# A change to a kernel

A Trainium2 kernel in Tile. Each change is traced through the code before it is run; then its result is given, and at the end why.

## The inputs

From the reference program:

~~~python
D_MODEL = 1024
BATCH = 1
SEQ = 1024
DEPTH = 1
GRID_W = 64
CTX_LEN = 256
N_HEADS = 8
QK_NOPE_DIM = 64
QK_ROPE_DIM = 32
V_HEAD_DIM = 64
Q_LORA_RANK = 256
KV_LORA_RANK = 128
ATTN_WIDTH = N_HEADS * V_HEAD_DIM
MLA_IN_WIDTH = Q_LORA_RANK + KV_LORA_RANK + QK_ROPE_DIM
ROPE_BASE = 10000.0
SOFTMAX_SCALE = (QK_NOPE_DIM + QK_ROPE_DIM) ** -0.5
Q_BLOCK = 128
SSM_WIDTH = D_MODEL - ATTN_WIDTH
SSM_GROUP = 16
N_SSM_GROUPS = SSM_WIDTH // SSM_GROUP
SSM_STATE = 64
DT_MIN = 0.001
DT_MAX = 0.1
IN_PROJ_WIDTH = MLA_IN_WIDTH + SSM_WIDTH
MIX_WIDTH = ATTN_WIDTH + SSM_WIDTH
N_EXPERT_GROUPS = 4
EXPERTS_PER_GROUP = 8
N_EXPERTS = N_EXPERT_GROUPS * EXPERTS_PER_GROUP
EXPERT_TOP_K = 2
D_FF_EXPERT = 256
ALPHA = (2 * DEPTH) ** 0.25
BETA = (8 * DEPTH) ** -0.25
EPS = 1e-6
kernel_name = "hymba_mla_s5_hmoe_deepnorm_dit"
_first_inputs = setup_inputs
_narrow_inputs = setup_inputs
~~~

The reference program's inputs, by name, type and shape:

~~~text
x: float32 [1, 1024, 1024]
c: float32 [1, 1024]
ctx: float32 [1, 256, 1024]
c_ctx: float32 [1024]
w_ada: float32 [1, 1024, 6144]
b_ada: float32 [1, 6144]
w_in: float32 [1, 1024, 928]
q_norm_g: float32 [1, 256]
kv_norm_g: float32 [1, 128]
w_uq: float32 [1, 256, 768]
w_ukv: float32 [1, 128, 1024]
ssm_a_re: float32 [1, 2, 32, 64]
ssm_a_im: float32 [1, 2, 32, 64]
ssm_log_dt: float32 [1, 2, 32]
ssm_b_re: float32 [1, 2, 32, 64, 16]
ssm_b_im: float32 [1, 2, 32, 64, 16]
ssm_c_re: float32 [1, 2, 32, 16, 64]
ssm_c_im: float32 [1, 2, 32, 16, 64]
ssm_d: float32 [1, 512]
w_glu: float32 [1, 512, 512]
b_glu: float32 [1, 512]
gn_attn_g: float32 [1, 512]
gn_ssm_g: float32 [1, 512]
w_o: float32 [1, 1024, 1024]
ln1_g: float32 [1, 1024]
ln1_b: float32 [1, 1024]
w_router_group: float32 [1, 1024, 4]
b_router_group: float32 [1, 4]
w_router_expert: float32 [1, 1024, 32]
b_router_expert: float32 [1, 32]
w_exp_gate: float32 [1, 32, 1024, 256]
w_exp_up: float32 [1, 32, 1024, 256]
w_exp_down: float32 [1, 32, 256, 1024]
ln2_g: float32 [1, 1024]
ln2_b: float32 [1, 1024]
~~~

## The kernel

This version passes the check below. Parts that the changes do not touch are left out, as marked.

~~~python
import math
from contextlib import ExitStack
import numpy as np
import concourse.bass as bass
import concourse.tile as tile
from concourse import mybir
F32 = mybir.dt.float32
F32R = mybir.dt.float32r
BF = mybir.dt.bfloat16
I32 = mybir.dt.int32
AF = mybir.ActivationFunctionType
OP = mybir.AluOpType
AX = mybir.AxisListType
D = 1024
NT = 1024
NC = 256
H = 8
NOPE, ROPE, VD = 64, 32, 64
G, P, HG = 32, 64, 16
T = 8
NE = 32
FF = 256
ALPHA = 2.0 ** 0.25
EPS = 1e-6
SCALE = (NOPE + ROPE) ** -0.5
GRID_W = 64
AGE = 6
SLOT, LIVE = 32, 1 << 40
NZR = 4096
RES1, RESA, RESB, RESC = 3, 3, 4, 0
NPA, NRS = 9, 9
NRAW, NSP, NRAW2, NHG = 8, 1, 31, 3
NOV = 1
RG = ((0, 3), (3, 8))
NZ5 = 24 * 1024
NQ = 4
RO = 1
class Mem:
    def __init__(self, base, n):
        self.base, self.n = base, n
        self.tensors, self.live, self.names = {}, {}, {}
        self.t = 1
        self.at = np.zeros(n // 32, np.int64)
    def alloc(self, n, name="", end=False):
        m = (n + 31) // 32
        w = np.lib.stride_tricks.sliding_window_view(self.at, m).max(1)
        ok = np.flatnonzero(w < LIVE)
        if not len(ok):
            raise MemoryError(f"{name} {n}: live " + str(sorted((s, self.names[s], v) for s, v in self.live.items())))
        if end:
            s = ok[-1]
        else:
            c = ok[ok % SLOT == 0] if m % SLOT == 0 else ok[[not self._breaks(i, m) for i in ok]]
            if m % SLOT:
                c = c[w[c] <= self.t - AGE]
            c = c if len(c) else ok
            s = c[np.argmin(w[c])]
        self.at[s:s + m] = LIVE
        s = int(s) * 32
        self.live[s] = m * 32
        self.names[s] = name
        return s
    def _breaks(self, i, m):
        return any((self.at[k * SLOT:(k + 1) * SLOT] < LIVE).all() for k in range(i // SLOT, (i + m - 1) // SLOT + 1)
                   if (k + 1) * SLOT <= len(self.at))
    def tensor(self, nc, s, n, dt):
        k = (self.base + 4 * s, n, dt)
        if k not in self.tensors:
            self.tensors[k] = nc.alloc_sbuf_tensor_at(f"m{k[0]}_{n}_{'r' if dt is F32R else 'f'}", [128, n], dt,
                                                      offset=k[0])
        return self.tensors[k][:]
    def zone(self, n, name="", end=False):
        s = self.alloc(n, name, end)
        z = Mem(self.base + 4 * s, n)
        z.tensors, z.s = self.tensors, s
        return z
    def drop(self, z):
        assert not z.live, z.names
        self.free(z.s)
    def room(self):
        k = len(self.at) // SLOT
        return int((self.at[:k * SLOT].reshape(k, SLOT).max(1) < LIVE).sum())
    def free(self, s):
        self.t += 1
        n = self.live.pop(s)
        self.at[s // 32:(s + n) // 32] = self.t
class Buf:
    def __init__(self, nc, mem, shape, name="", end=False):
        self.nc, self.mem, self.shape = nc, mem, shape
        self.n = int(np.prod(shape))
        self.s = mem.alloc(self.n, name, end)
    def _view(self, dt):
        v = self.mem.tensor(self.nc, self.s, self.n, dt)
        if len(self.shape) > 1:
            names = "abcdef"[:len(self.shape)]
            v = v.rearrange(f"p ({' '.join(names)}) -> p {' '.join(names)}",
                            **{c: k for c, k in zip(names[1:], self.shape[1:])})
        return v
    @property
    def f(self):
        return self._view(F32)
    @property
    def r(self):
        return self._view(F32R)
    @property
    def g(self):
        return self._view(F32R).bitcast(F32)
    def free(self):
        self.mem.free(self.s)
def layout(x, c, ctx, c_ctx, w_ada, b_ada, w_in, q_norm_g, kv_norm_g, w_uq, w_ukv,
           ssm_a_re, ssm_a_im, ssm_log_dt, ssm_b_re, ssm_b_im, ssm_c_re, ssm_c_im, ssm_d,
           w_glu, b_glu, gn_attn_g, gn_ssm_g, w_o, ln1_g, ln1_b,
           w_router_group, b_router_group, w_router_expert, b_router_expert,
           w_exp_gate, w_exp_up, w_exp_down, ln2_g, ln2_b):
    f = np.float32
    a = {}
    xs = np.asarray(x)[0]
    cs = np.asarray(ctx)[0]
    a["xT"] = xs.reshape(128, T, D).transpose(2, 1, 0).reshape(8, 128, NT).transpose(1, 0, 2)
    a["cT"] = cs.reshape(32, T, D).transpose(2, 1, 0).reshape(8, 128, NC).transpose(1, 0, 2)
    a["xn"] = xs.reshape(128, T, D)
    cc = np.stack([np.asarray(c)[0], np.asarray(c_ctx)], -1)
    a["cc"] = cc.reshape(8, 128, 2).transpose(1, 0, 2)
    oa = np.concatenate([np.arange(512 * j, 512 * j + 512) for j in (0, 2, 1, 3)] + [np.arange(2 * D, 6 * D)])
    a["wada"] = np.asarray(w_ada)[0][:, oa].reshape(8, 128, 6 * D)
    ba = np.zeros((3, 4, 32, 512), f)
    bb = np.asarray(b_ada)[0][oa].reshape(3, 4, 512)
    ba[:, :, 0] = bb
    ba[:, :, 1] = bb
    a["bada"] = ba.reshape(3, 128, 512)
    w = np.asarray(w_in)[0]
    z = np.zeros((D, 64), f)
    rp = w[:, 384:416]
    a["win"] = np.concatenate([w[:, 416:], w[:, :384], z, rp, rp[:, 16:], rp[:, :16]], 1)\
        .reshape(8, 128, 4, 256).transpose(2, 1, 0, 3)
    wq = np.asarray(w_uq)[0].reshape(256, H, 96)
    a["wuq"] = np.concatenate([wq, wq[:, :, 80:96], wq[:, :, 64:80]], 2).reshape(2, 128, D)
    wk = np.asarray(w_ukv)[0].reshape(128, H, 128)
    a["wukv"] = np.concatenate([wk[:, :, :64].reshape(128, 512), wk[:, :, 64:].reshape(128, 512)], 1)
    t = (np.arange(128)[None, :] * T + np.arange(T)[:, None]).reshape(-1)
    inv = (np.float32(10000.0) ** (-np.arange(0, 16, 2, dtype=f) / f(16))).astype(f)
    ang = np.concatenate([(t // GRID_W).astype(f)[:, None] * inv, (t % GRID_W).astype(f)[:, None] * inv], -1)
    ang = np.concatenate([ang, ang], -1).astype(f)
    sg = np.concatenate([-np.ones(16, f), np.ones(16, f)])
    a["rope"] = np.concatenate([np.ones((64, NT), f), np.cos(ang).T, (np.sin(ang) * sg).T], 0).astype(f)
    def dp(v):
        v = np.asarray(v)[0]
        return v.transpose(0, 2, 1).reshape(128, G)
    ld = np.broadcast_to(np.asarray(ssm_log_dt)[0][:, None, :], (2, P, G)).reshape(128, G)
    a["s5p"] = np.stack([dp(ssm_a_re), dp(ssm_a_im), ld], 1)
    br, bi = (np.asarray(v)[0].transpose(0, 2, 1, 3).reshape(128, G, HG) for v in (ssm_b_re, ssm_b_im))
    cr, ci = (np.asarray(v)[0].transpose(0, 3, 1, 2).reshape(128, G, HG) for v in (ssm_c_re, ssm_c_im))
    a["s5b"] = np.stack([br, bi, cr, ci], 1)
    dd = np.zeros((4, 32, 8), f)
    dd[:, :HG] = np.asarray(ssm_d)[0].reshape(8, 4, HG).transpose(1, 2, 0)
    ga = np.asarray(gn_attn_g)[0].reshape(H, VD).T
    a["cols"] = np.concatenate([
        np.concatenate([ga, ga], 0),
        np.asarray(gn_ssm_g)[0].reshape(4, 128).T,
        np.asarray(b_glu)[0].reshape(4, 128).T,
        np.asarray(q_norm_g)[0].reshape(2, 128).T,
        np.asarray(kv_norm_g)[0].reshape(1, 128).T,
        dd.reshape(128, 8)], 1)
    a["wglu"] = np.asarray(w_glu)[0].reshape(4, 128, 512)
    a["wo"] = np.asarray(w_o)[0].reshape(8, 128, D)
    a["lnv"] = np.stack([np.asarray(v)[0] for v in (ln1_g, ln1_b, ln2_g, ln2_b)])
    a["wr"] = np.concatenate([np.asarray(w_router_group)[0], np.asarray(w_router_expert)[0]], 1).reshape(8, 128, 36)
    a["br"] = np.concatenate([np.asarray(b_router_group)[0], np.asarray(b_router_expert)[0]])[None]
    gu = np.concatenate([np.asarray(w_exp_gate)[0], np.asarray(w_exp_up)[0]], -1)
    a["wx"] = np.concatenate([gu.reshape(NE, 8, 128, 2 * FF).transpose(0, 2, 1, 3).reshape(NE, 128, 16 * FF),
                              np.asarray(w_exp_down)[0].reshape(NE, 2, 128, D).transpose(0, 2, 1, 3)
                              .reshape(NE, 128, 2 * D)], -1)
    i16 = np.zeros((4, 32, 16), f)
    i16[:, :16] = np.eye(16, dtype=f)
    pi = np.arange(128, dtype=f)
    a["cst"] = np.concatenate([
        np.eye(128, dtype=f),
        (pi[:, None] < pi[None, :]).astype(f),
        np.broadcast_to(pi[None, :], (128, 128)),
        i16.reshape(128, 16),
        np.broadcast_to(np.arange(32, dtype=f)[None], (128, 32)),
        pi[:, None]], 1)
    return {k: np.ascontiguousarray(v, dtype=f) for k, v in a.items()}
def body(ctx, tc, a, out, dump=None, stop=99):
    nc = tc.nc
    V, A, Gp, PE, SP = nc.vector, nc.scalar, nc.gpsimd, nc.tensor, nc.sync
    ctx.enter_context(tc.manual_schedule(engines={mybir.EngineType.SP}))
    base = (nc.sbuf_base + 127) // 128 * 128
    NW = (nc.sbuf_usable_end - base) // 512 * 128
    nc.alloc_sbuf_tensor("arena", [128, NW + (base - nc.sbuf_base + 3) // 4], F32)
    pp = ctx.enter_context(tc.tile_pool(name="pp", bufs=1, space=bass.MemoryType.PSUM))
    dr = ctx.enter_context(tc.tile_pool(name="dr", bufs=1, space=bass.MemoryType.DRAM))
    mem = Mem(base, NW)
    ps = pp.tile([128, 8, 512], F32, name="ps")
    def buf(*shape, name="", end=False, zone=None):
        return Buf(nc, zone or mem, shape, name, end)
    if dump is None:
        def dump(*_):
            pass
    class Ring:
        def __init__(self, items):
            self.items, self.i = items, -1
        def __call__(self):
            self.i += 1
            return self.items[self.i % len(self.items)]
    def cp(o, i, scale=1.0):
        A.activation(o, i, AF.Copy, scale=scale)
    def tt(o, x, y, op, e=None):
        (e or V).tensor_tensor(o, x, y, op=op)
    def split(lo_r, raw, hi_r, hi_f):
        cp(hi_r, raw)
        tt(lo_r, raw, hi_f, OP.subtract)
    def mm3(o, lh, ll, rh, rl, start, stop_):
        PE.matmul(o, lh, rh, start=start, stop=False)
        PE.matmul(o, lh, rl, start=False, stop=False)
        PE.matmul(o, ll, rh, start=False, stop=stop_)
    cst = buf(128 * 3 + 16 + 32 + 1, name="cst", end=True)
    SP.dma_start(cst.f, a["cst"])
    ident, tri, slot, i16, e32, pidx = (cst.f[:, 0:128], cst.f[:, 128:256], cst.f[:, 256:384],
                                        cst.f[:, 384:400], cst.f[:, 400:432], cst.f[:, 432:433])
    cols = buf(27, name="cols", end=True)
    SP.dma_start(cols.f, a["cols"])
    ga_c, gs_c, bg_c, qg_c, kg_c, d_c = (cols.f[:, 0:8], cols.f[:, 8:12], cols.f[:, 12:16],
                                         cols.f[:, 16:18], cols.f[:, 18:19], cols.f[:, 19:27])
    misc = buf(1, name="misc", end=True)
    V.memset(misc.f, -0.5)
    mhalf = misc.f
    ones = buf(128, name="ones", end=True)
    V.memset(ones.f, 1.0)
    def powmh(o, i):
        Gp.tensor_tensor(o, i, mhalf.to_broadcast(list(i.shape)), op=OP.pow)
    Ud = dr.tile([T, 512, 192], F32, name="Ud")
    Kd = dr.tile([HG, G, 240], F32, name="Kd")
    Rd = dr.tile([128, G, 2, 128], F32, name="Rd")
    Gd = dr.tile([T, 512, 128], F32, name="Gd")
    Wid = dr.tile([128, G, 2, 128], F32, name="Wid")
    Hd = dr.tile([NT, D], F32, name="Hd")
    Yd = dr.tile([2 * NT, D], F32, name="Yd")
    class later_on:
        def __init__(self, n):
            self.n = n
        def __enter__(self):
            self.p = tc.cur_priority
            tc.cur_priority = self.p + self.n
        def __exit__(self, *_):
            tc.cur_priority = self.p
    a8 = rS = None
    z5 = mem.zone(NZ5, "z5")
    def s5_setup():
# ... lines 250 to 290 left out
        def cmul(o, x, y, n):
            yr, yi = (y[:, i][:, None, :].to_broadcast([128, n, G]) for i in range(2))
            w = buf(n, G, name="cm", zone=z5)
            for ri, (p, q, op) in enumerate(((yr, yi, OP.subtract), (yi, yr, OP.add))):
                tt(o[:, :, ri], x[:, :, 0], p, OP.mult)
                tt(w.f, x[:, :, 1], q, OP.mult)
                tt(o[:, :, ri], o[:, :, ri], w.f, op)
            w.free()
# ... lines 299 to 326 left out
        def put(n):
            for _ in range(n):
                d, w = st.pop(0)
                SP.dma_start(d, w.f if len(w.shape) == 3 else w.f[:, :, :, 0:8].rearrange("p g r j h -> p g r (j h)"))
                w.free()
        Ke = buf(8, 15, HG, name="Ke", zone=z5)
        V.memset(ps[:, 4, 0:480], 0.0)
        for gc in range(8):
# ... lines 335 to 357 left out
            R = buf(4, 2, 9, HG, name="R", zone=z5)
# ... lines 359 to 427 left out
    def load_win(q):
        for kk in range(2):
            win[q, kk] = lo, hi = buf(4, 256, name="win_lo"), buf(4, 256, name="win_hi")
            SP.dma_start(lo.f, a["win"][q, :, 4 * kk:4 * kk + 4])
    def split_win(q):
        for kk in range(2):
            lo, hi = win[q, kk]
            split(lo.r, lo.f, hi.r, hi.g)
# ... lines 436 to 440 left out
    def load_x(i, k0=0, k1=8):
        nm, o, n, st = blocks[i]
        m = 1024 // n
        for k in range(k0, k1, m):
            xl, xh = buf(m, n, name="x_lo"), buf(m, n, name="x_hi")
            SP.dma_start(xl.f, a[nm][:, k:k + m, o:o + n])
            for z in range(m):
                xb[i, k + z] = (xl, xh, z)
    def split_x(i, ks):
        nm, o, n, st = blocks[i]
        for k in ks:
            xl, xh, z = xb[i, k]
            V.tensor_scalar(xl.f[:, z], xl.f[:, z], scx.f[:, k, st:st + 1], shx.f[:, k, st:st + 1],
                            op0=OP.mult, op1=OP.add)
            if z == 1024 // n - 1:
                split(xl.r, xl.f, xh.r, xh.g)
    def rms_rows(psb, n, width):
        t, r, w = (buf(n, name="rms") for _ in range(3))
        V.tensor_scalar(t.f, psb, 1.0 / width, EPS, op0=OP.mult, op1=OP.add)
        A.activation(r.f, t.f, AF.Sqrt)
        V.reciprocal(r.f, r.f)
        tt(w.f, r.f, r.f, OP.mult)
        tt(w.f, w.f, t.f, OP.mult)
        V.tensor_scalar(w.f, w.f, -0.5, 1.5, op0=OP.mult, op1=OP.add)
        tt(r.f, r.f, w.f, OP.mult)
        t.free(), w.free()
        return r
    def accum(i, ft, b, ks):
        n = blocks[i][2]
        for k in ks:
            wl, wh = win[ft // 2, k // 4]
            xl, xh, z = xb[i, k]
            s = slice(ft % 2 * 128, ft % 2 * 128 + 128)
            mm3(ps[:, b, :n], wh.r[:, k % 4, s], wl.r[:, k % 4, s], xh.r[:, z], xl.r[:, z], k == 0, k == 7)
# ... lines 475 to 530 left out
    s5 = s5_setup()
    next(s5)
    ada_half(0)
    load_x(0)
# ... lines 535 to 537 left out
    split_win(0)
    next(s5)
    ada_half(1)
    next(s5)
    split_win(1)
    split_x(0, range(4, 8))
# ... lines 544 to 554 left out
    for ft in range(4):
        finish(0, ft, bs[ft])
    next(s5)
    split_x(1, range(8))
    for ft in range(4):
        b = rA()
        accum(1, ft, b, range(8))
        finish(1, ft, b)
        next(s5)
    for _ in s5:
        pass
# ... lines 566 to 577 left out
    def free_x(i):
        for k in range(8):
            if xb[i, k][2] == 0:
                xb[i, k][0].free(), xb[i, k][1].free()
# ... lines 582 to 598 left out
    for ft in range(8):
# ... lines 600 to 605 left out
        if ft % 2:
            for kk in range(2):
                for w_ in win.pop((ft // 2, kk)):
                    w_.free()
        if ft == 3:
            U = buf(G, 192, name="U", end=True)
# ... lines 612 to 625 left out
    def Wn(n):
        return Wc.f[:, n] if n < 32 else Wl.f[:, n - 32]
# ... lines 628 to 662 left out
    NK = (NT + NC) // 128
    v = buf(NK, 512, name="v", end=True)
    ring2 = Ring([(0, 1), (2, 3), (4, 5)])
    NB = 2
# ... lines 667 to 677 left out
    def flat(d):
        return ps[:, d[0]:d[0] + 2, :].rearrange("p a n -> p (a n)")
    def ck(o, n):
        lo, hi = ckn[o // 512]
        return hi.r[:, o % 512:o % 512 + n], lo.r[:, o % 512:o % 512 + n]
    class Head:
        def __init__(self, h):
            self.h, self.i, self.p = h, h % NB, {}
            self.hs = slice(h * 64, h * 64 + 64)
    def values(kt):
        mm3(ps[:, 6, :], *ck(kt * 128, 128), wkv_h.r[:, 512:], wkv_l.r[:, 512:], True, True)
        cp(v.f[:, kt], ps[:, 6, :])
    def keys(a_):
        d, i = ring2(), a_.i
        for hf in range(2):
            mm3(ps[0:64, d[hf], :], wkv_h.r[:, a_.hs], wkv_l.r[:, a_.hs], *ck(hf * 512, 512), True, True)
        p = flat(d)[0:64]
        cp(kh[i].r[0:64, 0:NT], p)
        tt(kl[i].r[0:64, 0:NT], p, kh[i].g[0:64, 0:NT], OP.subtract)
    def keys_c(a_):
        b, i = ring2()[0], a_.i
        p = ps[0:64, b, 0:NC]
        mm3(p, wkv_h.r[:, a_.hs], wkv_l.r[:, a_.hs], *ck(NT, NC), True, True)
        cp(kh[i].r[0:64, NT:], p)
        tt(kl[i].r[0:64, NT:], p, kh[i].g[0:64, NT:], OP.subtract)
    def queries(a_):
        d = a_.d = ring2()
        for hf in range(2):
            for k in range(2):
                w_ = slice(a_.h * 128, a_.h * 128 + 128)
                lo, hi = cqn[k][hf]
                mm3(ps[:, d[hf], :], wuq_h[k].r[:, w_], wuq_l[k].r[:, w_], hi.r, lo.r, k == 0, k == 1)
    def turned(a_):
        a_.ql = buf(NT, name="ql")
        tt(a_.ql.f, flat(a_.d), rope.f, OP.mult)
    def rotate(a_):
        x = a_.ql
        t = buf(NT, name="qrot")
        cp(t.f[64:96], x.f[96:128])
        tt(x.f[64:96], x.f[64:96], t.f[64:96], OP.add)
        t.free()
    def parts(a_):
        a_.qh = buf(NT, name="qh")
        x, xh = a_.ql, a_.qh
        cp(xh.r[0:96], x.f[0:96])
        tt(x.r[0:96], x.f[0:96], xh.g[0:96], OP.subtract)
    def peak(a_, q):
        if q == 0:
            a_.mx = buf(2, 8, name="mx")
        d = ring2()
        for hf in range(2):
            PE.matmul(ps[:, d[hf], :], a_.qh.r[0:96, q * 128:(q + 1) * 128],
                      kh[a_.i].r[0:96, hf * 512:hf * 512 + 512], start=True, stop=True)
        V.reduce_max(a_.mx.f[:, 0, q:q + 1], flat(d), axis=AX.X)
    def peak_c(a_, q):
        d = ring2()
        for j in range(4):
            PE.matmul(ps[:, d[j // 2], j % 2 * 256:j % 2 * 256 + 256], a_.qh.r[0:96, (q + j) * 128:(q + j + 1) * 128],
                      kh[a_.i].r[0:96, NT:], start=True, stop=True)
        V.reduce_max(a_.mx.f[:, 1, q:q + 4], ps[:, d[0]:d[0] + 2, :].rearrange("p a (b n) -> p (a b) n", b=2),
                     axis=AX.X)
    def peak_all(a_):
        tt(a_.mx.r[:, 0], a_.mx.f[:, 0], a_.mx.f[:, 1], OP.max)
    def peak_row(a_):
        mx, d = a_.mx, ring2()
        for q in range(8):
            PE.matmul(ps[0:1, d[q // 4], (q % 4) * 128:(q % 4) * 128 + 128], mx.r[:, 0, q:q + 1], identr.r,
                      start=True, stop=True)
        cp(a_.qh.r[96:97], flat(d)[0:1], scale=-1.0)
        mx.free()
    def scores(a_, kt):
        i, xh, x = a_.i, a_.qh, a_.ql
        ks = slice(kt * 128, (kt + 1) * 128)
        d = ring2()
        for hf in range(2):
            o, q_ = ps[:, d[hf], :], slice(hf * 512, hf * 512 + 512)
            PE.matmul(o, kh[i].r[0:97, ks], xh.r[0:97, q_], start=True, stop=False)
            PE.matmul(o, kh[i].r[0:96, ks], x.r[0:96, q_], start=False, stop=False)
            PE.matmul(o, kl[i].r[0:96, ks], xh.r[0:96, q_], start=False, stop=True)
        p = a_.p[kt] = buf(NT, name="P")
        A.activation(p.f, flat(d), AF.Exp, scale=SCALE)
# ... lines 759 to 775 left out
    def sums(a_):
        a_.sm = buf(2, 128, name="sm")
        for j in range(4):
            PE.matmul(ps[32 * j:32 * j + 32, 7, 0:256], ones.f[:, 0:32], a_.acc.f[:, j * 256:j * 256 + 256],
                      start=True, stop=True)
        a_.acc.free()
        cp(a_.sm.f.rearrange("p a n -> p (a n)"), ps[:, 7, 0:256])
    def inverse(a_):
        a_.rc, o = buf(4, 2, name="rc"), ps[:, 7, 0:256].rearrange("p (a n) -> p a n", a=2)
        for k in range(2):
            PE.transpose(o[:, k], a_.sm.f[:, k], ident)
        V.reciprocal(a_.rc.f.rearrange("p j k -> p k j"), o[:, :, 0::32])
        a_.sm.free()
    def divide(a_):
        a_.sq = buf(512, name="osq")
        for q in range(4):
            for hf in range(2):
                PE.matmul(ps[hf * 64:hf * 64 + 64, 7, q * 128:q * 128 + 128],
                          a_.rc.f[:, 2 * hf + q // 2, q % 2:q % 2 + 1].to_broadcast([128, 64]), ident,
                          start=True, stop=True)
        tt(a_.o.f, a_.o.f, ps[:, 7, :], OP.mult)
        A.activation(a_.sq.f, a_.o.f, AF.Square)
        a_.rc.free()
    def finish_head(a_):
        o, h = a_.o, a_.h
        tt(sqa.f, sqa.f, a_.sq.f, OP.add)
        if h % 2 == 0:
            attn.append(buf(NT, name="attn"))
        rows = slice((h % 2) * 64, (h % 2) * 64 + 64)
        for hf in range(2):
            A.activation(attn[h // 2].f[rows, hf * 512:hf * 512 + 512], o.f[hf * 64:hf * 64 + 64], AF.Identity,
                         scale=ga_c[hf * 64:hf * 64 + 64, h:h + 1])
        o.free(), a_.sq.free()
    def ada():
        ws = []
        for n in range(17):
# ... lines 812 to 814 left out
            if n:
                k, w = (n - 1) % 8, ws.pop(0)
                for j in range(4):
                    PE.matmul(ps[32 * j:32 * j + 32, 7, :], cs.f[:, k, :], w.f[:, j * 512:(j + 1) * 512],
# ... lines 819 to 824 left out
    def readout():
        M, U = buf(G, 128, name="M"), buf(G, 128, name="U")
# ... lines 827 to 830 left out
        def wout(gq):
            Wo.append(buf(4, 2, 128, name="Wout"))
            SP.dma_start(Wo[gq].f, Rd[:, 4 * gq:4 * gq + 4])
        def state(gq):
            gs = slice(4 * gq, 4 * gq + 4)
            Xa = Xs[gq] = buf(2, 4, 128, name="Xa")
            V.tensor_copy(Xa.f[0:64, :, :, 1:], Wl.f[0:64, 0:127, :, gs].rearrange("p n r g -> p r g n"))
            cp(Xa.f[64:128, :, :, 0:127], Wl.f[64:128, 0:127, :, gs][:, ::-1].rearrange("p n r g -> p r g n"))
            V.tensor_copy(Xa.f[0:64, :, :, 0], xc.f[0:64, :, gs])
            V.tensor_copy(Xa.f[64:128, :, :, 127], xc.f[64:128, :, gs])
# ... lines 841 to 874 left out
    def bcast(nm, row, g, rng):
        r, d = buf(NT, name="bc"), rng()
        for hf in range(2):
            PE.matmul(ps[:, d[hf], :], sel.f[:, 2 * row + hf], mod.f[:, g], start=True, stop=True)
        V.tensor_copy(r.f, flat(d))
        md[nm] = r
    def wo_load(k, e=SP):
        wol[k] = buf(D, name="wo_l")
        e.dma_start(wol[k].f, a["wo"][k])
    def x_load(i, e=SP):
        xa.append(buf(NT, name="xa"))
        e.dma_start(xa[i].f, a["xn"][:, i])
    def wo_gate(k, e=None):
        tt(wol[k].f, wol[k].f, md["g_a"].f, OP.mult, e)
    def high(hs, k, src, n=NT, zone=None):
        hs[k] = buf(n, name="hi", zone=zone)
        cp(hs[k].r, src[k].f)
    def low(hs, k, src, out=None):
        tt((out or src)[k].r, src[k].f, hs[k].g, OP.subtract)
# ... lines 894 to 916 left out
    def gelu(k):
        A.activation(g32[k].f, g32[k].f, AF.Gelu_apprx_tanh)
    def g_split(k):
        gl_[k] = buf(NT, name="g_lo", zone=zg)
        high(gh, k, g32, zone=zg)
        low(gh, k, g32, gl_)
    def norms(row, parts_):
        for o, src in parts_:
            V.tensor_scalar(o, src, 1.0 / 512, EPS, op0=OP.mult, op1=OP.add)
        powmh(rst.f[:, row], rst.f[:, row])
    aux, ro, sd = ada(), readout(), side()
    TILES = ((), (0,), (1,), (2, 3), (4,), (5,), (6,), (7,), (), ())
# ... lines 929 to 935 left out
    for h in range(-1, H):
        cur, nxt, nn, prev = (heads[i] if 0 <= i < H else None for i in (h, h + 1, h + 2, h - 1))
        for kt in range(NK):
            if nxt and kt == 0:
                keys(nxt)
                keys_c(nxt)
            if cur:
                scores(cur, kt)
            else:
                values(kt)
                next(aux, None)
            if kt:
                if cur:
                    gain(cur, kt - 1)
            elif prev:
                gain(prev, NK - 1)
            if prev and 1 <= kt <= 4:
                (sums, inverse, divide, finish_head)[kt - 1](prev)
            if nxt:
# ... lines 955 to 970 left out
            if h == 0:
                next(aux, None)
            if h == 0 and kt == 0:
                Wc.free()
            if h == H - 2 and kt == 1:
                for w_ in [wkv_l, wkv_h] + wuq_l + wuq_h + [w_ for q in ckn + cqn[0] + cqn[1] for w_ in q]:
                    w_.free()
                cs.free(), bada.free()
            if (h - H + 2) * NK + kt >= RO:
                next(ro, None)
            if (h, kt) == (H - 2, 3) or h == H - 1 and kt:
                next(sd, None)
    for _ in ro:
        pass
    for _ in sd:
        pass
    def first(i, ks=range(4)):
        ts_ = slice(i * 128, i * 128 + 128)
        for hf in range(2):
            ns = slice(hf * 512, hf * 512 + 512)
            for k in ks:
                mm3(ps[:, fd[i][hf], :], ah[k].r[:, ts_], attn[k].r[:, ts_], woh[k].r[:, ns], wol[k].r[:, ns],
                    k == 0, k == 3)
    def first_evac(i):
        V.scalar_tensor_tensor(xa[i].f, flat(fd[i]), rs_[:, i:i + 1], xa[i].f, op0=OP.mult, op1=OP.add)
# ... lines 996 to 1063 left out
    def glu(ft, d, ks):
        for hf in range(2):
            cs_ = slice(hf * 512, hf * 512 + 512)
            for k in ks:
                w_ = slice(ft * 128, (ft + 1) * 128)
                mm3(ps[:, d[hf], :], wgh[k].r[:, w_], wgl[k].r[:, w_], gh[k].r[:, cs_], gl_[k].r[:, cs_], k == 0, k == 3)
    def glu_out(ft, d):
        sg, g = buf(NT, name="sg"), g32[ft]
        for hf in range(2):
            cs_ = slice(hf * 512, hf * 512 + 512)
            A.activation(sg.f[:, cs_], ps[:, d[hf], :], AF.Sigmoid, bias=bg_c[:, ft:ft + 1])
        tt(g.f, g.f, sg.f, OP.mult)
        sg.free()
        shi[ft] = buf(NT, name="s_hi")
        cp(shi[ft].r, g.f, scale=gs_c[:, ft:ft + 1])
        sqs[ft] = buf(NT, name="sq")
        A.activation(sqs[ft].f, g.f, AF.Square)
        V.scalar_tensor_tensor(g.r, g.f, gs_c[:, ft:ft + 1], shi[ft].g, op0=OP.mult, op1=OP.subtract)
    def squares(ft):
        for j in range(4):
            PE.matmul(ps[32 * j:32 * j + 32, 4, 0:256], ones.f[:, 0:32], sqs[ft].f[:, j * 256:j * 256 + 256],
                      start=ft == 0, stop=ft == 3)
        sqs[ft].free()
# ... lines 1087 to 1103 left out
    NX, NXS = 16, 1
# ... lines 1105 to 1107 left out
        def __init__(self):
            self.lo, self.hi = [], [None] * 4
    def piece(it, w, q, e=SP):
        it.lo.append(buf(NT, name="w_lo"))
        e.dma_start(it.lo[q].f, w[:, q * NT:(q + 1) * NT])
    its, todo = {}, [(j, q) for j in range(n_it) for q in range(6)]
    def pump(reserve, must=-1, n=99, e=SP):
        while todo:
            j, q = todo[0]
            if j > must and (mem.room() <= reserve or n <= 0):
                break
            todo.pop(0)
            n -= 1
            if not q:
                it = its.setdefault(j, Item())
                it.w = a["wx"][j] if j < NE else None
                if j >= NE:
                    er = e.value_load(Ed[0:1, j - NE:j - NE + 1], min_val=0, max_val=NE - 1)
                    it.w = a["wx"][bass.ds(er, 1)].rearrange("o p f -> (o p) f")
            piece(its[j], its[j].w, q, e)
    def SPLIT(j):
        return range(0) if j < NRAW or j >= NRAW2 else range(4 if j % 2 or NSP else 2)
    def wsplit(it, qs, e=None):
        for q in qs:
            it.hi[q] = buf(NT, name="w_hi")
            cp(it.hi[q].r, it.lo[q].f)
            tt(it.lo[q].r, it.lo[q].f, it.hi[q].g, OP.subtract, e)
    NI = NE + NX
    zr = mem.zone(NZR, "zr", end=True)
    lasting = []
    def rbuf(*shape):
        w = buf(*shape, name="rt", zone=zr)
        lasting.append(w)
        return w
    def bc(ap, *shape):
        return ap.to_broadcast([128, *shape])
    def bf(w, *shape):
        n = int(np.prod(shape))
        v = w.mem.tensor(nc, w.s, w.n, F32).bitcast(BF)[:, 0:n]
        names = "abcd"[:len(shape)]
        return v.rearrange(f"p ({' '.join(names)}) -> p {' '.join(names)}", **dict(zip(names[1:], shape[1:])))
    L = rbuf(8, 36)
# ... lines 1150 to 1165 left out
    def route(i0, i1):
        n = i1 - i0
        T_ = slice(i0, i1)
        tr = []
        def tmp(*shape):
            w = buf(*shape, name="rt", zone=zr)
            tr.append(w)
            return w.f
        def first_max(x, m_, m, o):
            k, ix = tmp(n, m_), tmp(n)
            V.reduce_max(m, x, axis=AX.X)
            yield
            tt(k, x, bc(m[:, :, None], n, m_), OP.is_equal)
            yield
            V.scalar_tensor_tensor(k, k, -64.0, bc(e64.f[:, None, 0:m_], n, m_), op0=OP.mult, op1=OP.add)
            yield
            V.tensor_reduce(ix, k, axis=AX.X, op=OP.min)
            yield
            tt(o, bc(e32[:, None, 0:m_], n, m_), bc(ix[:, :, None], n, m_), OP.is_equal)
            yield
# ... lines 1186 to 1209 left out
        yield
        for i in range(i0, i1):
            o = ps[:, 6, (i - i0) * NE:(i - i0 + 1) * NE]
            PE.matmul(o, trib, Ab[:, i], start=True, stop=i == 0)
            for k in range(i):
# ... lines 1215 to 1235 left out
        for k in range(5):
            for c_ in range(2):
                tt(Bvb[:, 8 * c_ + i0:8 * c_ + i1, k], oh.f[:, c_, T_], bc(w3b[:, k, c_, T_, None], n, NE), OP.mult)
            yield
        for i in range(i0, i1):
            for c_ in range(2):
                Rb = bf(Rr(), 128)
                V.tensor_scalar(Rb, slotb, rk.f[:, c_, i:i + 1], None, op0=OP.is_equal)
                PE.matmul(ps[:, bS, 0:5 * NE], Rb, Bvb[:, 8 * c_ + i].rearrange(f2),
                          start=i == 0 and c_ == 0, stop=i == 7 and c_ == 1)
            yield
        for w in tr:
            w.free()
    gate, idx, dst = (buf(NI, name="slots", end=True) for _ in range(3))
    def slots(b, n, o):
        S, big, fi, fd = (buf(*s_, name="rt", zone=zr) for s_ in ((5, n), (n,), (n,), (n,)))
        P_ = ps[:, b, 0:5 * n].rearrange("p (a b) -> p a b", a=5)
        V.tensor_copy(S.f, P_)
        V.scalar_tensor_tensor(fd.f, S.f[:, 1], 128.0, S.f[:, 0], op0=OP.mult, op1=OP.add)
        V.tensor_scalar(big.f, S.f[:, 0], 0.0, 1.0e6, op0=OP.is_equal, op1=OP.mult)
        V.tensor_scalar(fi.f, fd.f, 1025.0, -1024.0, op0=OP.is_ge, op1=OP.mult)
        V.scalar_tensor_tensor(fd.f, fd.f, -1.0, big.f, op0=OP.add, op1=OP.add)
        tt(idx.f[:, o:o + n].bitcast(I32), fi.f, fd.f, OP.add)
        V.tensor_copy(dst.f[:, o:o + n].bitcast(I32), fd.f)
        tt(gate.f[:, o:o + n], S.f[:, 2], S.f[:, 3], OP.add)
        tt(gate.f[:, o:o + n], gate.f[:, o:o + n], S.f[:, 4], OP.add)
        for w in (S, big, fi, fd):
            w.free()
    Td = dr.tile([128, 3, NX], I32, name="Td")
    Ed = dr.tile([1, NX], I32, name="Ed")
# ... lines 1266 to 1268 left out
        def tmp(*shape):
            w = buf(*shape, name="rt", zone=zr)
            tr.append(w)
            return w.f
# ... lines 1273 to 1291 left out
            V.tensor_copy(inc2, inc)
            tt(inc2[:, k:], inc[:, k:], inc[:, :NE - k], OP.add)
            inc, inc2 = inc2, inc
            yield
        tt(exc, inc, ext, OP.subtract)
        pm = tmp(2, 8, NE)
        for c_ in range(2):
            tt(pm[:, c_], oh.f[:, c_], bc(exc[:, None, :], 8, NE), OP.mult)
        yield
        V.reduce_sum(q_, pm, axis=AX.X)
        tt(q_, q_, jj, OP.add)
        V.tensor_scalar(jj, jj, 0.0, None, op0=OP.is_gt)
        tt(q_, q_, jj, OP.mult)
        V.tensor_scalar(q_, q_, -1.0, None, op0=OP.add)
        yield
        ohx, Bx = (buf(*s_, name="rt", zone=zr) for s_ in ((16, NX // 2), (16, 5, NX // 2)))
        tr.append(ohx), tr.append(Bx)
        ohxb, Bxb = bf(ohx, 16, NX), bf(Bx, 16, 5, NX)
        tt(ohxb, bc(q_.rearrange(f2)[:, :, None], 16, NX), bc(e32[:, None, 0:NX], 16, NX), OP.is_equal)
        for k in range(5):
            tt(Bxb[:, :, k], ohxb, bc(w3b[:, k].rearrange(f2)[:, :, None], 16, NX), OP.mult)
            if k % 2:
                yield
        for i in range(0, 16, 4):
            for k in range(i, i + 4):
                V.tensor_scalar(bf(Rr(), 128), slotb, rkx.rearrange(f2)[:, k:k + 1], None, op0=OP.is_equal)
            yield
            for k in range(i, i + 4):
                PE.matmul(ps[:, bS, 0:5 * NX], bf(Rr.items[(Rr.i + 1 + k) % 4], 128), Bxb[:, k].rearrange(f2),
                          start=k == 0, stop=k == 15)
        yield
        slots(bS, NX, NE)
        yield
        ci, exf, exe = tmp(NX, NE), tmp(NX), tmp(NX)
        tt(ci, bc(inc[:, None, :], NX, NE), bc(e32[:, 0:NX, None], NX, NE), OP.is_le)
        yield
        V.reduce_sum(exf, ci, axis=AX.X)
        V.tensor_scalar(exe.bitcast(I32), exf, float(NE - 1), None, op0=OP.min)
        V.tensor_scalar(nx.f.bitcast(I32), inc[:, NE - 1:NE], -float(NXS), 0.0, op0=OP.add, op1=OP.max)
        yield
        yield
        for k, w_ in enumerate((idx, dst, gate)):
            SP.dma_start(Td[:, k], w_.f[:, NE:].bitcast(I32))
        SP.dma_start(Ed, exe[0:1].bitcast(I32))
        for w in tr + lasting:
            w.free()
        mem.drop(zr)
        oh.free(), Bv.free()
    ze = mem.zone(1280 + 8 * 32, "ze", end=True)
    scr = buf(NT // 2, name="scr", end=True).f.bitcast(BF)
    hg = []
    rAU, rY, rD = Ring([2, 3]), Ring([4, 5]), Ring([(0, 1), (2, 3)])
    wsum = buf(36, name="wsum", end=True)
    def router():
        gT, bT = buf(8, 128, name="gT"), buf(8, 128, name="bT")
        for z in range(2):
            for w_, o, b in ((G2, gT, 4), (B2, bT, 5)):
                for k in range(4):
                    PE.transpose(ps[:, b, k * 128:k * 128 + 128], w_[:, (4 * z + k) * 128:(4 * z + k + 1) * 128], ident)
                cp(o.f[:, 4 * z:4 * z + 4].rearrange("p k n -> p (k n)"), ps[:, b, :])
        for k in range(8):
            PE.matmul(ps[:, 4, 0:36], bT.f[:, k], wr.f[:, k], start=k == 0, stop=k == 7)
        tt(wr.f, wr.f, gT.f[:, :, 0:36], OP.mult)
        for k in range(8):
            PE.matmul(ps[:, 5, 0:36], ones.f, wr.f[:, k], start=k == 0, stop=k == 7)
        tt(brt.f, brt.f, ps[:, 4, 0:36], OP.add)
        V.tensor_copy(wsum.f, ps[:, 5, 0:36])
        gT.free(), bT.free()
    def mm(i, hf, ks=range(4)):
        ts_ = slice(i * 128, i * 128 + 128)
        ns = slice(hf * 512, hf * 512 + 512)
        if (i, hf) in done:
            return
        if not hf and i not in dd:
            dd[i] = rD()
        if 3 in ks:
            done.add((i, hf))
        for k in ks:
            mm3(ps[:, dd[i][hf], :], shi[k].r[:, ts_], g32[k].r[:, ts_], woh[4 + k].r[:, ns], wol[4 + k].r[:, ns],
                k == 0, k == 3)
    def evac(i, hf):
        if not hf:
            st_[i] = buf(8, name="st", zone=ze)
        x = xa[i].f[:, hf * 512:hf * 512 + 512]
        V.scalar_tensor_tensor(x, ps[:, dd[i][hf], :], rst.f[:, 1, i // 2, i % 2:i % 2 + 1], x, op0=OP.mult, op1=OP.add,
                               accum_out=st_[i].f[:, hf:hf + 1])
    def turn(i, z):
        if not z:
            hTs[i] = buf(8, 128, name="hT")
        for k in range(4 * z, 4 * z + 4):
            PE.transpose(ps[:, 4 + z, k % 4 * 128:k % 4 * 128 + 128], xa[i].f[:, k * 128:k * 128 + 128], ident)
        cp(hTs[i].f[:, 4 * z:4 * z + 4].rearrange("p k n -> p (k n)"), ps[:, 4 + z, :])
    def logits(i, ks=range(8)):
        for k in ks:
            PE.matmul(ps[:, 6, i % 2 * 64:i % 2 * 64 + 36], hTs[i].f[:, k], wr.f[:, k], start=k == 0, stop=k == 7)
        if 7 in ks:
            hTs[i].free()
    def mean(i):
        m = st_[i].f
        V.tensor_scalar(m[:, 2:3], m[:, 0:1], m[:, 1:2], -1.0 / D, op0=OP.add, op1=OP.mult)
        A.activation(scr, xa[i].f, AF.Square, bias=m[:, 2:3], accum_out=m[:, 3:4])
    def dev(i):
        m = st_[i].f
        V.tensor_scalar(m[:, 4:5], m[:, 3:4], 1.0 / D, EPS, op0=OP.mult, op1=OP.add)
        powmh(m[:, 5:6], m[:, 4:5])
    def shift(i):
        m = st_[i].f
        tt(m[:, 6:7], m[:, 2:3], m[:, 5:6], OP.mult)
        A.activation(xa[i].f, xa[i].f, AF.Identity, scale=m[:, 5:6], bias=m[:, 6:7])
    def take(i):
        m = st_[i].f
        V.scalar_tensor_tensor(L.f[:, i], ps[:, 6, i % 2 * 64:i % 2 * 64 + 36], m[:, 5:6], brt.f, op0=OP.mult, op1=OP.add)
        V.scalar_tensor_tensor(L.f[:, i], wsum.f, m[:, 6:7], L.f[:, i], op0=OP.mult, op1=OP.add)
    def rows_out(i):
        h = buf(NT, name="h")
        tt(h.f, xa[i].f, G2, OP.mult)
        tt(h.f, h.f, B2, OP.add)
        SP.dma_start(Hd[i * 128:i * 128 + 128], h.f)
        if i == 0:
            dump("h0", h.f, (128, NT))
        h.free(), st_[i].free()
    def residual(i):
        tt(xa[i].f, xa[i].f, A1, OP.mult, Gp)
        tt(xa[i].f, xa[i].f, C1, OP.add, Gp)
    def rows(j):
        it = its.setdefault(j, Item())
        it.ds, it.gt = dst.f[:, j:j + 1].bitcast(I32), gate.f[:, j:j + 1]
        gather(it, idx.f[:, j:j + 1].bitcast(I32))
    def gather(it, ix):
        it.h = rG()
        Gp.indirect_dma_start(out=it.h.f, out_offset=None, in_=Hd,
                              in_offset=bass.IndirectOffsetOnAxis(ap=ix, axis=0),
                              bounds_check=NT - 1, oob_is_err=False)
    def h_t(it):
        it.hh, it.hl = [], []
        for z in range(2):
            for k in range(4):
                PE.transpose(ps[:, z, k * 128:(k + 1) * 128], it.h.f[:, (4 * z + k) * 128:(4 * z + k + 1) * 128], ident)
        for z in range(2):
            hh, hl = buf(4, 128, name="hT_h", zone=zt), None
            if it.hi[2 * z] is None:
                cp(hh.f.rearrange(f2), ps[:, z])
            else:
                hl = buf(4, 128, name="hT_l", zone=zt)
                cp(hh.r.rearrange(f2), ps[:, z])
                tt(hl.r.rearrange(f2), ps[:, z], hh.g.rearrange(f2), OP.subtract)
            it.hh.append(hh), it.hl.append(hl)
    def product(o, xh, xl, c_, wh, wl, ns, start, stop_):
        if wh is None:
            PE.matmul(o, xh.f[:, c_], wl.f[:, ns], start=start, stop=stop_)
        else:
            mm3(o, xh.r[:, c_], xl.r[:, c_], wh.r[:, ns], wl.r[:, ns], start, stop_)
    def release(ws):
        for w_ in ws:
            if w_ is not None:
                w_.free()
    def gate_up(it):
        b = rAU()
        for k in range(8):
            z, c_ = k // 4, k % 4
            w_ = slice(k % 2 * 512, k % 2 * 512 + 512)
            product(ps[:, b, :], it.hh[z], it.hl[z], c_, it.hi[k // 2], it.lo[k // 2], w_, k == 0, k == 7)
        it.b = b
        release(it.hh + it.hl + it.lo[:4] + it.hi[:4])
    def act(it):
        s_, it.z = buf(FF, name="silu", zone=ze), buf(FF, name="z", zone=ze)
        A.activation(s_.f, ps[:, it.b, 0:FF], AF.Silu)
        V.scalar_tensor_tensor(it.z.f, ps[:, it.b, FF:], it.gt, s_.f, op0=OP.mult, op1=OP.mult)
        s_.free()
    def z_t(it):
        for k in range(2):
            PE.transpose(ps[:, 6, k * 128:(k + 1) * 128], it.z.f[:, k * 128:(k + 1) * 128], ident)
        it.z.free()
        it.zt = buf(2, 128, name="zT", zone=ze)
        cp(it.zt.f.rearrange(f2), ps[:, 6, 0:256])
    def down(it):
        it.by = []
        for hf in range(2):
            ns = slice(hf * 512, hf * 512 + 512)
            b = rY()
            for k in range(2):
                PE.matmul(ps[:, b, :], it.zt.f[:, k], it.lo[4 + k].f[:, ns], start=k == 0, stop=k == 1)
            it.by.append(b)
        release([it.zt] + it.lo[4:])
    def store(it):
        y = buf(NT, name="y")
        for hf in range(2):
            ns = slice(hf * 512, hf * 512 + 512)
            tt(y.f[:, ns], ps[:, it.by[hf], :], g_f.f[:, ns], OP.mult)
        st = Gp.indirect_dma_start(out=Yd, out_offset=bass.IndirectOffsetOnAxis(ap=it.ds, axis=0), in_=y.f,
                                   in_offset=None, bounds_check=2 * NT - 1, oob_is_err=False)
        y.free()
        for o_ in sts:
            tc.declare_no_dep(st.ins, o_.ins, reason="rows of other assignments")
        sts.append(st)
    sts, st_, dd, hTs, done = [], {}, {}, {}, set()
    def steps(g, n=1):
        for _ in range(n):
            next(g, None)
    pump(RES1)
    ra = route(*RG[0])
    t4 = [(i, hf) for i in range(2) for hf in range(2)]
    for i, hf in t4:
        mm(i, hf, range(2))
    for k in range(3):
        squares(k)
    for i, hf in t4:
        mm(i, hf, range(2, 3))
    squares(3)
    sm = buf(2, 128, name="sm")
    cp(sm.f.rearrange(f2), ps[:, 4, 0:256])
    for i, hf in t4[:2]:
        mm(i, hf, range(3, 4))
    o = ps[:, 7, 0:256].rearrange("p (a n) -> p a n", a=2)
    for k in range(2):
        PE.transpose(o[:, k], sm.f[:, k], ident)
    norms(1, [(rst.f[:, 1].rearrange("p j k -> p k j"), o[:, :, 0::32])])
    sm.free()
    for i, hf in t4[2:]:
        mm(i, hf, range(3, 4))
    for s in range(8):
        mm(s, 0)
        i = s - 1
        if s:
            if i:
                shift(i - 1)
            evac(i, 1)
            mean(i)
            turn(i, 0)
            turn(i, 1)
            if i > 0:
                logits(i - 1)
                rows_out(i - 1)
            dev(i)
            if i > RG[0][1]:
                steps(ra, NRS)
        mm(s, 1)
        if not s:
            router()
        evac(s, 0)
        if i > 0:
            take(i - 1)
            if RG[0][1] <= i < 6:
                steps(ra, NRS)
    for w_ in shi + g32 + wol[4:] + woh[4:] + [rst]:
        w_.free()
    zt = mem.zone(2048, "zt", end=True)
    hg.extend(buf(NT, name="hg") for _ in range(NHG))
    rG = Ring(hg)
    for w_ in hg:
        Gp.memset(w_.f, 0.0)
    pump(0, n=NPA)
    logits(6)
    turn(7, 0)
    shift(6)
    evac(7, 1)
    turn(7, 1)
    mean(7)
    logits(7)
    rows_out(6)
    dev(7)
    take(6)
    steps(ra, 99)
    shift(7)
    take(7)
    rb = route(*RG[1])
    steps(rb, 3)
    steps(rb, 5)
    rows_out(7)
    steps(rb, 99)
    slots(bS, NE, 0)
    md["sc"].free(), md["sh"].free()
    for j in range(NHG):
        rows(j)
    pump(RESA, 0)
    wsplit(its[0], SPLIT(0))
    h_t(its[0])
    ov = overflow()
    for j in range(n_it + 1):
        it, nx_, pv = its.get(j), its.get(j + 1), its.get(j - 1)
        if it:
            gate_up(it)
        pump(RESB, j + 2)
        if j + NHG < n_it:
            rows(j + NHG)
        if nx_:
            wsplit(nx_, SPLIT(j + 1))
        if it:
            act(it)
        if nx_:
            h_t(nx_)
        if pv:
            down(pv)
        if it:
            z_t(it)
        if pv:
            store(pv)
        if 2 <= j < 10:
            residual(j - 2)
        steps(ov, NOV)
        pump(RESC)
    for _ in ov:
        pass
    ms.close()
    for w_ in lnv:
        w_.free()
    ln2 = [buf(NT, name="ln2") for _ in range(2)]
    for i in range(2):
        SP.dma_start(ln2[i].f, a["lnv"][2 + i:3 + i, :].to_broadcast([128, NT]))
    nreg = nc.values_load(nx.f[0:1].bitcast(I32), min_val=0, max_val=NX - 1)
    xi = buf(4, name="xi")
    with tc.For_i(0, nreg, 1) as i:
        er = SP.value_load(Ed[0:1, bass.ds(i + NXS, 1)], min_val=0, max_val=NE - 1)
        SP.dma_start(xi.f[:, 0:3].bitcast(I32), Td[:, :, bass.ds(i + NXS, 1)].rearrange("p a b -> p (a b)"))
        it = Item()
        for q in range(6):
            piece(it, a["wx"][bass.ds(er, 1)].rearrange("o p f -> (o p) f"), q)
        it.ds, it.gt = xi.f[:, 1:2].bitcast(I32), xi.f[:, 2:3]
        gather(it, xi.f[:, 0:1].bitcast(I32))
        h_t(it)
        gate_up(it)
        act(it)
        z_t(it)
        down(it)
        store(it)
    xi.free()
    for w_ in hg:
        w_.free()
    ys = []
    for i in range(8):
        y = buf(NT, name="y0"), buf(NT, name="y1")
        for k in range(2):
            SP.dma_start(y[k].f, Yd[k * NT + i * 128:k * NT + i * 128 + 128])
        ys.append(y)
    for i in range(8):
        y0, y1 = ys[i]
        x = xa[i]
        tt(y0.f, y0.f, y1.f, OP.add, Gp)
        tt(x.f, x.f, y0.f, OP.add)
        st = buf(4, 6, name="bn")
        for q in range(2):
            V.bn_stats(st.f[:, q], x.f[:, q * 512:q * 512 + 512])
        V.bn_aggr(st.f[:, 2, 0:2], st.f[:, 0:2].rearrange("p a b -> p (a b)"))
        V.tensor_scalar(st.f[:, 2, 1:2], st.f[:, 2, 1:2], EPS, None, op0=OP.add)
        powmh(st.f[:, 2, 2:3], st.f[:, 2, 1:2])
        V.scalar_tensor_tensor(st.f[:, 3, 0:1], st.f[:, 2, 0:1], -1.0, st.f[:, 2, 2:3], op0=OP.mult, op1=OP.mult)
        A.activation(x.f, x.f, AF.Identity, scale=st.f[:, 2, 2:3], bias=st.f[:, 3, 0:1])
        tt(x.f, x.f, ln2[0].f, OP.mult)
        tt(x.f, x.f, ln2[1].f, OP.add, Gp if i % 2 else V)
        SP.dma_start(out[:, i], x.f)
_INS = ["x", "c", "ctx", "c_ctx", "w_ada", "b_ada", "w_in", "q_norm_g", "kv_norm_g", "w_uq", "w_ukv",
        "ssm_a_re", "ssm_a_im", "ssm_log_dt", "ssm_b_re", "ssm_b_im", "ssm_c_re", "ssm_c_im", "ssm_d",
        "w_glu", "b_glu", "gn_attn_g", "gn_ssm_g", "w_o", "ln1_g", "ln1_b",
        "w_router_group", "b_router_group", "w_router_expert", "b_router_expert",
        "w_exp_gate", "w_exp_up", "w_exp_down", "ln2_g", "ln2_b"]
def kernel(**inputs):
    import concourse.bacc as bacc
    from concourse.bass_utils import run_bass_kernel_spmd
    arrays = layout(**{n: inputs[n] for n in _INS})
    nc = bacc.Bacc("TRN2", target_bir_lowering=False, num_devices=1)
    a = {n: nc.dram_tensor("in_" + n, v.shape, F32, kind="ExternalInput").ap() for n, v in arrays.items()}
    out = nc.dram_tensor("out_0", (128, T, D), F32, kind="ExternalOutput").ap()
    with tile.TileContext(nc) as tc, ExitStack() as ctx:
        body(ctx, tc, a, out)
    r = run_bass_kernel_spmd(nc, [{"in_" + n: v for n, v in arrays.items()}], core_ids=[0])
    return r.results[0]["out_0"].reshape(1, NT, D)
~~~

## The check

Each version is built for the chip and then run in the instruction-level simulator with its race detector on. The run must end, and the outputs must be finite and agree with the reference within bounds. A version can fail by a data race, a semaphore race, a deadlock, NaN or inf, wrong values, a read of memory that it has not written, or a refusal by the build. The simulator fills memory that was never written with NaN and refuses most reads of bytes that still belong to an earlier tile. Tile gives a tile its slot at its first write; tiles of one tag take their slots in the order in which the code first writes them, while other ready work may be reordered; a deadlock over slots is found when the kernel is built.

## Change 1, to the kernel above

~~~diff
--- before.py
+++ after.py
@@ -28,7 +28,7 @@
 SLOT, LIVE = 32, 1 << 40
 NZR = 4096
 RES1, RESA, RESB, RESC = 3, 3, 4, 0
-NPA, NRS = 9, 9
+NPA, NPB, NRS = 9, 99, 9
 NRAW, NSP, NRAW2, NHG = 8, 1, 31, 3
 NOV = 1
 RG = ((0, 3), (3, 8))
@@ -1489,7 +1489,12 @@
         for _ in range(n):
             next(g, None)
     pump(RES1)
-    ra = route(*RG[0])
+    rq = [(i1, route(i0, i1)) for i0, i1 in RG]
+    def routed(i, n):
+        while n and rq and rq[0][0] <= i:
+            if next(rq[0][1], rq) is rq:
+                rq.pop(0)
+            n -= 1
     t4 = [(i, hf) for i in range(2) for hf in range(2)]
     for i, hf in t4:
         mm(i, hf, range(2))
@@ -1523,16 +1528,14 @@
                 logits(i - 1)
                 rows_out(i - 1)
             dev(i)
-            if i > RG[0][1]:
-                steps(ra, NRS)
+            routed(i - 1, NRS)
         mm(s, 1)
         if not s:
             router()
         evac(s, 0)
         if i > 0:
             take(i - 1)
-            if RG[0][1] <= i < 6:
-                steps(ra, NRS)
+            routed(i, NRS)
     for w_ in shi + g32 + wol[4:] + woh[4:] + [rst]:
         w_.free()
     zt = mem.zone(2048, "zt", end=True)
@@ -1551,19 +1554,17 @@
     rows_out(6)
     dev(7)
     take(6)
-    steps(ra, 99)
+    routed(7, 99)
+    take(7)
     shift(7)
-    take(7)
-    rb = route(*RG[1])
-    steps(rb, 3)
-    steps(rb, 5)
+    routed(8, 9)
     rows_out(7)
-    steps(rb, 99)
+    routed(8, 99)
     slots(bS, NE, 0)
     md["sc"].free(), md["sh"].free()
     for j in range(NHG):
         rows(j)
-    pump(RESA, 0)
+    pump(RESA, 0, NPB)
     wsplit(its[0], SPLIT(0))
     h_t(its[0])
     ov = overflow()
~~~

### Trace

1. The diff, hunk by hunk.
- Hunk 1: adds the constant `NPB = 99`. No memory is touched.
- Hunk 2: `ra` is replaced by a queue `rq` of two generators, `(3, route(0, 3))` and `(8, route(3, 8))`, and a helper `routed(i, n)`. Routing touches `L`, zone `zr`, `ps[:, 6]` and `ps[:, bS]`.
- Hunk 3: the two guarded `steps(ra, NRS)` calls in the `s` loop become `routed(i - 1, NRS)` and `routed(i, NRS)`.
- Hunk 4: `steps(ra, 99)` becomes `routed(7, 99)`. `take(7)` moves in front of `shift(7)`, which touches `st_[7]` columns 5 and 6, `L.f[:, 7]` and `ps[:, 6, 64:100]`. The `rb` steps become `routed(8, 9)` and `routed(8, 99)`. `pump(RESA, 0)` gains the argument `NPB`.

2. `pump(RESA, 0, NPB)`. The signature is `pump(reserve, must=-1, n=99, e=SP)`. The third positional argument is `n`, and 99 is its default, so the call is identical to the old one.

3. Does building both generators early emit anything early? `route` contains `yield`, so `route(3, 8)` runs no line until the first `next`. Its `tmp` allocations in `zr` start only when `routed` advances it. The test `rq[0][0] <= i` looks at the head of the queue only, so the second generator needs the first popped and `i >= 8`.

4. The old schedule of `ra`, with `RG[0][1] = 3` and `i = s - 1`.
- First site, `i > 3`: s = 5, 6, 7.
- Second site, `3 <= i < 6`: s = 4, 5, 6.
- That gives six calls of 9 steps, 54 in all, and then `steps(ra, 99)` drains the rest.

5. The new schedule.
- First site `routed(i - 1, 9)` needs `3 <= i - 1`, so i = 4, 5, 6 and s = 5, 6, 7. This matches the old one.
- Second site `routed(i, 9)` needs `3 <= i`, so i = 3, 4, 5, 6 and s = 4, 5, 6, 7. The call at s = 7 is new.
- s = 1 gives `routed(-1, 9)`, and s = 2 gives `routed(0, 9)` and `routed(1, 9)`. All do nothing.
- The first advance is at s = 4, after `take(2)`. By then `take(0)` (s = 2), `take(1)` (s = 3) and `take(2)` have written `L.f[:, 0:3]`, the range `T_ = slice(0, 3)`.
- Once the first generator is popped the head is 8, and no call up to `routed(7, 99)` passes `8 <= i`. The second generator stays untouched until `take(7)` is traced.

6. Could the extra call at s = 7 clobber bank 6? Routing writes `ps[:, 6, (i - i0) * NE:(i - i0 + 1) * NE]`, columns 0 to 96 for the first group, with `start=True`. `logits(i)` uses columns 0:36 or 64:100 of the same bank. At s = 7 the order is `logits(5)`, first site, `take(5)`, second site. The new call follows `take(5)` and precedes `logits(6)`, so no logits are pending in bank 6 at that point. It does anything only if the generator outlasts 54 steps. Lines of `route` are left out, so its step count cannot be formed.

7. `routed(8, 9)` against `steps(rb, 3)` and `steps(rb, 5)`: nine decrements of `n` against eight steps. `routed(7, 99)` has the same 99 steps that `steps(ra, 99)` had before. The second generator therefore gets one more step before `rows_out(7)`. `rows_out(7)` reads `xa[7]`, `G2` and `B2`, writes a fresh `h` and `Hd`, and frees `st_[7]` in zone `ze`. The printed lines of `route` name none of these. `routed(8, 99)` then allows 99 steps on top of 9, against 8 + 99 before, so `slots(bS, NE, 0)` still follows the end of routing.

8. The swap of `take(7)` and `shift(7)`. The buffer is `st_[i] = buf(8, name="st", zone=ze)`, created in `evac(7, 0)`. The writers of its columns:
- columns 0 and 1: `accum_out=st_[i].f[:, hf:hf + 1]` in `evac`
- column 2: `V.tensor_scalar(m[:, 2:3], ...)` in `mean`
- column 3: `accum_out=m[:, 3:4]` in `mean`
- columns 4 and 5: `dev`, the second through `powmh(m[:, 5:6], m[:, 4:5])`
- column 6: `tt(m[:, 6:7], m[:, 2:3], m[:, 5:6], OP.mult)` in `shift`, and nowhere else.

9. The reads in `take`. The first line reads `m[:, 5:6]`, which `dev(7)` wrote earlier, and `ps[:, 6, 64:100]` from `logits(7)`. The second line is `V.scalar_tensor_tensor(L.f[:, i], wsum.f, m[:, 6:7], L.f[:, i], op0=OP.mult, op1=OP.add)`, which reads column 6. For tiles 0 to 5, `shift(i - 1)` comes at the top of trip s and `take(i - 1)` at its end. For tile 6 the tail has `shift(6)` before `take(6)`. For tile 7 the new order traces the read of `m[:, 6:7]` first and the only write second. Both are VectorE instructions. The Trainium skill, page "PSUM — Partial Sum Buffer", states that the VectorE queue is strict FIFO. Tile draws dependencies from trace order, so this pair is a write after a read, and the read runs first on every schedule.

10. What do those 4 bytes per partition hold? `st_` buffers are not pool tiles. `Mem.tensor` caches `alloc_sbuf_tensor_at` by `(offset, n, dt)`, so two `st` buffers at one offset share one tensor name. The placement in `ze` decides whether tile 7 inherits a valid column 6.
- `ze` has 1280 + 256 = 1536 words, or 48 units of 32, and starts with `t = 1` and `at` all zero.
- For `buf(8)`, `m = 1`. Candidates are units where `_breaks` is false, filtered by `w[c] <= self.t - AGE`. If none remain, `c = ok`. The choice is `np.argmin(w[c])`.
- `st_[0]`: both slots are wholly free, the list is empty, and `ok` gives unit 0.
- One `st` is freed per `rows_out`, at s = 2 to 7, each before that trip's `evac(s, 0)`. So `t` is 1, 2, 3, 4, 5 at the allocation of `st_[1]` to `st_[5]`, and `t - AGE < 0` empties the filter. `argmin` over `ok` picks the lowest unit with `at = 0`: units 1 to 5.
- `st_[6]`: `t = 6`, the bound is 0, and only unused units pass: unit 6.
- `st_[7]`: `t = 7`, the bound is 1. Freed units carry 2 to 7 and fail it, so unit 7 is taken.
No earlier `st` lived at unit 7. Column 6 of that tensor has no write under its own name before `take(7)`. The bytes are either never written or left by an earlier buffer in the region that `ze` took over.

11. Does the swap disturb `xa[7]`? `take` does not name `xa`. `shift(7)` still precedes `rows_out(7)` and follows `turn(7, 1)` and `mean(7)`, so the normalised rows are unaffected.

12. Weighing. Steps 2 to 7 and 11 close. No operand, engine or allocation size changes, so a build refusal is not expected from the printed lines. The fault of steps 9 and 10 is certain on every schedule: `take(7)` reads `st_[7]` column 6 before `shift(7)` writes it. If the bytes belong to an earlier tensor, the simulator refuses the read. If they were never written, it is a read of memory that the version has not written. By this late stage an earlier owner is likely. Wrong routing of 128 tokens would only come later. The version is forecast to fail on this read.

Verdict before the run: it reads memory that it has not written, or goes out of bounds (chance of passing: 4 in 100).

### Result

The version read memory that it had not written, or went out of bounds.

~~~text
RuntimeError: Attempt to read data for sbuf tensor m185984_8_f_5217 (id: 319) accessed memory that's potentially conflicting with
  - m182016_1024_r_4312 (line 69, 
~~~

## Trying a fix

Steps 9 and 10 found this fault. The refused tensor `m185984_8_f_5217` is 8 words wide, as `st_[7]` is; its bytes still belong to the 1024-word `m182016_1024_r_4312`, whose 4096 bytes from 182016 cover 185984. The message is cut there. `shift(7)` must again precede `take(7)`.

~~~diff
--- before.py
+++ after.py
@@ -1556,6 +1556,6 @@
     take(6)
     routed(7, 99)
+    shift(7)
     take(7)
-    shift(7)
     routed(8, 9)
     rows_out(7)
~~~

With `shift(7)` first, column 6 of `st_[7]` is written before `take(7)` reads it, as for tiles 0 to 6. The queue `rq`, `routed` and `NPB` stay. The second route still starts only after `take(7)`, and its one extra step before `rows_out(7)` changes no data. The remaining risk is the different order of allocations in `zr` or of bank 6 use, should the first route outlast 54 steps; left-out lines hide that, but it looks small. Chance of passing: 93 in 100.

The patched version passed the check.

The pass confirms that tracing `shift(7)` before `take(7)` closes the refused read, with the rest of the change in place. The patched version was not run on a chip. It is a cure: column 6 is written before it is read. It gives up only the swap; `rq`, `routed` and `NPB` stay, and this run tested them together without the swap. That the extra step "changes no data" leans on left-out lines of `route`.

## Why change 1 failed

The deciding rule comes from the code: `shift(i)`, the one printed writer of column 6 of the statistics buffer, must be traced before `take(i)`. The kernel before the change kept that order for all eight tiles.

A chip would be harmed too (not run): by the code, stale bytes would scale `wsum` and enter the router logits `L.f[:, 7]` of 128 tokens.

The trace in hindsight. Steps 8 and 9 decided it, and they hold. One line of step 10 is false: it speaks of two wholly free slots for `st_[0]`, but the 48 units of `ze` hold only one whole slot of 32, so units 32 to 47 pass `_breaks`. The age filter `w[c] <= self.t - AGE` is what empties the list, and `ok` still gives unit 0. Step 10 recounts to unit 7 for `st_[7]`; the base of `ze` is not printed, so the match to the offset in the message is only likely. The message settles the doubt of steps 10 and 12: the bytes had an earlier owner. Step 6 left the extra `routed(i, NRS)` call at s = 7 open, and step 7 rested on left-out lines of `route`. The patched version keeps those calls and passes, so they do no harm the check can see.

To carry over. When two helper calls on the same tile are swapped, list the columns of the shared statistics buffer that each one writes and reads, including side writes such as `m[:, 6:7]` in `shift`, and check that every read still follows its writer in trace order.
